# Expert loop of the MoE layer: first trip peeled on the scalar and vector engines with early weight splitting, residual and gate folded into the accumulator, final rows stored per token tile

A Trainium2 kernel in raw Bass, reviewed for correctness before it was run.

## The reference

~~~python
import jax, jax.numpy as jnp
from jax import lax
import numpy as np
D_MODEL = 1024
BATCH = 1
SEQ = 256
DEPTH = 2
D_A = 512
CONV_WIDTH = 3
H_B = 4
DK_B = 128
DV_B = 128
D_BK = H_B * DK_B
D_BV = H_B * DV_B
HGRN_CHUNK = 16
G_C = 4
GC_CH = 128
D_C = G_C * GC_CH
SGU_CHUNK = 128
D_FF = 2816
N_EXPERTS = 8
TOP_K = 2
D_FF_EXPERT = 2816
N_DENSE = (DEPTH + 1) // 2
N_MOE = DEPTH // 2
N_IN = 3 * D_A + 2 * D_BK + 2 * D_BV + 2 * D_C + 3 * D_MODEL
EPS = 1e-6
LB_FLOOR = 1e-30
kernel_name = "hybrid_conv_hgrn2_gmlp_moe_adaln"
def rmsnorm(x, w):
    xf = x.astype(jnp.float32)
    y = xf * lax.rsqrt(jnp.mean(xf * xf, axis=-1, keepdims=True) + EPS)
    return (y * w.astype(jnp.float32)).astype(x.dtype)
def short_conv_mixer(gate_b, gate_c, h, conv_w):
    z = gate_c * h
    seq = z.shape[1]
    zp = jnp.pad(z, ((0, 0), (CONV_WIDTH - 1, 0), (0, 0)))
    y = conv_w[0] * zp[:, CONV_WIDTH - 1:CONV_WIDTH - 1 + seq]
    for k in range(1, CONV_WIDTH):
        y = y + conv_w[k] * zp[:, CONV_WIDTH - 1 - k:CONV_WIDTH - 1 - k + seq]
    return gate_b * y
def hgrn2_mixer(q, f_raw, i, g, lb, norm_w):
    bsz, seq, _ = q.shape
    nc = seq // HGRN_CHUNK
    f32 = jnp.float32
    fr = f_raw.astype(f32)
    lb = lb.astype(f32)
    log_f = jnp.logaddexp(jnp.log(jnp.maximum(lb, LB_FLOOR)), jnp.log1p(-lb) + jax.nn.log_sigmoid(fr))
    k = (1.0 - lb) * jax.nn.sigmoid(-fr)
    qf = jax.nn.silu(q.astype(f32))
    v = i.astype(f32)
    def to_chunks(t, d):
        return t.reshape(bsz, nc, HGRN_CHUNK, H_B, d).transpose(1, 0, 3, 2, 4)
    xs = (to_chunks(qf, DK_B), to_chunks(k, DK_B), to_chunks(v, DV_B), to_chunks(log_f, DK_B))
    causal = jnp.tril(jnp.ones((HGRN_CHUNK, HGRN_CHUNK), dtype=bool))[:, :, None]
    def chunk_step(state, inp):
        qc, kc, vc, lc = inp
        b = jnp.cumsum(lc, axis=2)
        diff = b[:, :, :, None, :] - b[:, :, None, :, :]
        decay = jnp.where(causal, jnp.exp(jnp.where(causal, diff, 0.0)), 0.0)
        scores = jnp.einsum('bhtd,bhsd,bhtsd->bhts', qc, kc, decay)
        o = (jnp.einsum('bhts,bhsv->bhtv', scores, vc)
             + jnp.einsum('bhtd,bhdv->bhtv', qc * jnp.exp(b), state))
        b_last = b[:, :, -1:, :]
        new_state = (jnp.exp(b_last[:, :, 0, :])[..., None] * state
                     + jnp.einsum('bhsd,bhsv->bhdv', kc * jnp.exp(b_last - b), vc))
        return new_state, o
    state0 = jnp.zeros((bsz, H_B, DK_B, DV_B), f32)
    _, o = lax.scan(chunk_step, state0, xs)
    o = o.transpose(1, 0, 3, 2, 4).reshape(bsz, seq, H_B, DV_B)
    o = o * lax.rsqrt(jnp.mean(o * o, axis=-1, keepdims=True) + EPS) * norm_w.astype(f32).reshape(H_B, DV_B)
    o = o.reshape(bsz, seq, D_BV) * jax.nn.silu(g.astype(f32))
    return o.astype(q.dtype)
def chunked_sgu(u, v, norm_w, w_s, b_s):
    bsz, seq, _ = u.shape
    v = rmsnorm(v, norm_w)
    vg = v.reshape(bsz, seq // SGU_CHUNK, SGU_CHUNK, G_C, GC_CH)
    tril = jnp.tril(jnp.ones((SGU_CHUNK, SGU_CHUNK), dtype=w_s.dtype))
    mixed = jnp.einsum('gts,bnsgc->bntgc', w_s * tril, vg) + b_s.T[None, None, :, :, None]
    return u * mixed.reshape(bsz, seq, D_C)
def hybrid_mixer(h, lb, w_in, conv_w, hgrn_norm_w, sgu_norm_w, sgu_w, sgu_b, w_br_a, w_br_b, w_br_c, w_o):
    sizes = (D_A, D_A, D_A, D_BK, D_BK, D_BV, D_BV, D_C, D_C, D_MODEL, D_MODEL, D_MODEL)
    split_idx = np.cumsum(sizes)[:-1].tolist()
    proj = h @ w_in
    (a_b, a_c, a_h, b_q, b_f, b_i, b_g, c_u, c_v, gate_a, gate_b, gate_c) = jnp.split(proj, split_idx, axis=-1)
    y_a = short_conv_mixer(a_b, a_c, a_h, conv_w) @ w_br_a
    y_b = hgrn2_mixer(b_q, b_f, b_i, b_g, lb, hgrn_norm_w) @ w_br_b
    y_c = chunked_sgu(c_u, c_v, sgu_norm_w, sgu_w, sgu_b) @ w_br_c
    merged = jax.nn.sigmoid(gate_a) * y_a + jax.nn.sigmoid(gate_b) * y_b + jax.nn.sigmoid(gate_c) * y_c
    return merged @ w_o
def swiglu(h, w1, w3, w2):
    return (jax.nn.silu(h @ w1) * (h @ w3)) @ w2
def moe_swiglu(h, router_w, router_b, w1, w3, w2):
    logits = (h @ router_w).astype(jnp.float32) + router_b.astype(jnp.float32)
    top_v, top_i = lax.top_k(logits, TOP_K)
    top_p = jax.nn.softmax(top_v, axis=-1)
    gates = jnp.sum(jax.nn.one_hot(top_i, N_EXPERTS, dtype=jnp.float32) * top_p[..., None], axis=-2)
    gates = gates.astype(h.dtype)
    out = jnp.zeros_like(h)
    for e in range(N_EXPERTS):
        out = out + gates[..., e:e + 1] * swiglu(h, w1[e], w3[e], w2[e])
    return out
def setup_inputs(seed: int = 0) -> dict:
    key = jax.random.key(seed)
    ks = jax.random.split(key, 32)
    f32 = jnp.float32
    def nrm(k, shape, scale):
        return jax.random.normal(k, shape, f32) * scale
    return {
        "x": nrm(ks[0], (BATCH, SEQ, D_MODEL), 1.0),
        "c": nrm(ks[1], (BATCH, D_MODEL), 1.0),
        "ada_w": nrm(ks[2], (DEPTH, D_MODEL, 6 * D_MODEL), D_MODEL ** -0.5),
        "ada_b": nrm(ks[3], (DEPTH, 6 * D_MODEL), 0.02),
        "norm_mix_w": 1.0 + nrm(ks[4], (DEPTH, D_MODEL), 0.02),
        "norm_ffn_w": 1.0 + nrm(ks[5], (DEPTH, D_MODEL), 0.02),
        "w_in": nrm(ks[6], (DEPTH, D_MODEL, N_IN), D_MODEL ** -0.5),
        "conv_w": nrm(ks[7], (DEPTH, CONV_WIDTH, D_A), CONV_WIDTH ** -0.5),
        "hgrn_lb_logits": nrm(ks[8], (DEPTH, D_BK), 0.5),
        "hgrn_norm_w": 1.0 + nrm(ks[9], (DEPTH, D_BV), 0.02),
        "sgu_norm_w": 1.0 + nrm(ks[10], (DEPTH, D_C), 0.02),
        "sgu_w": nrm(ks[11], (DEPTH, G_C, SGU_CHUNK, SGU_CHUNK), SGU_CHUNK ** -0.5),
        "sgu_b": 1.0 + nrm(ks[12], (DEPTH, G_C, SGU_CHUNK), 0.1),
        "w_br_a": nrm(ks[13], (DEPTH, D_A, D_MODEL), D_A ** -0.5),
        "w_br_b": nrm(ks[14], (DEPTH, D_BV, D_MODEL), D_BV ** -0.5),
        "w_br_c": nrm(ks[15], (DEPTH, D_C, D_MODEL), D_C ** -0.5),
        "w_o": nrm(ks[16], (DEPTH, D_MODEL, D_MODEL), D_MODEL ** -0.5),
        "ffn_w1": nrm(ks[17], (N_DENSE, D_MODEL, D_FF), D_MODEL ** -0.5),
        "ffn_w3": nrm(ks[18], (N_DENSE, D_MODEL, D_FF), D_MODEL ** -0.5),
        "ffn_w2": nrm(ks[19], (N_DENSE, D_FF, D_MODEL), D_FF ** -0.5),
        "moe_router_w": nrm(ks[20], (N_MOE, D_MODEL, N_EXPERTS), D_MODEL ** -0.5),
        "moe_router_b": nrm(ks[21], (N_MOE, N_EXPERTS), 0.01),
        "moe_w1": nrm(ks[22], (N_MOE, N_EXPERTS, D_MODEL, D_FF_EXPERT), D_MODEL ** -0.5),
        "moe_w3": nrm(ks[23], (N_MOE, N_EXPERTS, D_MODEL, D_FF_EXPERT), D_MODEL ** -0.5),
        "moe_w2": nrm(ks[24], (N_MOE, N_EXPERTS, D_FF_EXPERT, D_MODEL), D_FF_EXPERT ** -0.5),
        "final_norm_w": 1.0 + nrm(ks[25], (D_MODEL,), 0.02),
    }
def reference(x, c, ada_w, ada_b, norm_mix_w, norm_ffn_w, w_in, conv_w, hgrn_lb_logits, hgrn_norm_w,
              sgu_norm_w, sgu_w, sgu_b, w_br_a, w_br_b, w_br_c, w_o, ffn_w1, ffn_w3, ffn_w2,
              moe_router_w, moe_router_b, moe_w1, moe_w3, moe_w2, final_norm_w):
    p = jax.nn.softmax(hgrn_lb_logits.astype(jnp.float32), axis=0)
    lb_all = jnp.clip(jnp.cumsum(p, axis=0) - p[0:1], 0.0, 1.0)
    c_act = jax.nn.silu(c)
    for l in range(DEPTH):
        mod = (c_act @ ada_w[l] + ada_b[l])[:, None, :]
        sh1, sc1, g1, sh2, sc2, g2 = jnp.split(mod, 6, axis=-1)
        h = rmsnorm(x, norm_mix_w[l]) * (1.0 + sc1) + sh1
        x = x + g1 * hybrid_mixer(h, lb_all[l], w_in[l], conv_w[l], hgrn_norm_w[l], sgu_norm_w[l], sgu_w[l],
                                  sgu_b[l], w_br_a[l], w_br_b[l], w_br_c[l], w_o[l])
        h = rmsnorm(x, norm_ffn_w[l]) * (1.0 + sc2) + sh2
        j = l // 2
        if l % 2 == 0:
            ffn = swiglu(h, ffn_w1[j], ffn_w3[j], ffn_w2[j])
        else:
            ffn = moe_swiglu(h, moe_router_w[j], moe_router_b[j], moe_w1[j], moe_w3[j], moe_w2[j])
        x = x + g2 * ffn
    return rmsnorm(x, final_norm_w)
_drawn_inputs = setup_inputs
def setup_inputs(seed=0):
    import zlib
    import numpy as np
    out = dict(_drawn_inputs(seed))
    spreads = {}
    factors = {'hgrn_lb_logits': 3.821,
     'hgrn_norm_w': 14.009,
     'sgu_norm_w': 17.71,
     'moe_router_b': 33.455,
     'final_norm_w': 7.944,
     'norm_ffn_w': 3.29}
    for name, (base, spread) in spreads.items():
        noise = np.random.default_rng([zlib.crc32(name.encode()), seed]).standard_normal(out[name].shape)
        drawn = base * np.exp(spread * noise) if base else spread * noise
        out[name] = __import__('jax').numpy.asarray(drawn.astype(out[name].dtype))
    for name, factor in factors.items():
        out[name] = (out[name] * factor).astype(out[name].dtype)
    return out
~~~

## The kernel before

This version passed the check below.

Parts that the change does not touch are left out, as marked.

~~~python
from contextlib import ExitStack
import concourse.bass as bass
from concourse import mybir
P = 128
F32 = mybir.dt.float32
F32R = mybir.dt.float32r
I32 = mybir.dt.int32
U32 = mybir.dt.uint32
U8 = mybir.dt.uint8
ALU = mybir.AluOpType
ACT = mybir.ActivationFunctionType
AX_X = mybir.AxisListType.X
T = 256
TT = T // P
D = 1024
KD = D // P
HB = 4
FF = 2816
NF = FF // P
NE = 8
DEPTH = 2
EPS = 1e-6
LB_FLOOR = 1e-30
NLEV = 9
CAP = 104
JEX = -(-T // CAP) - 1
REX = (2 * T) // (CAP + 1)
MAXI = NE + REX
COLS = {n: 512 * c for c, n in enumerate(["ab", "ac", "ah", "q", "f", "i", "g", "u", "v"])}
GATE0 = {"a": 4608, "b": 5632, "c": 6656}
NO_LEVEL = [("f", 0), ("f", 1), ("q", 0), ("q", 1), ("i", 1)]
HEAD_GROUPS = ["f", "q", "ab", "ac", "ah", "i", "v", "u", "g"]
BRANCHES = ["a", "c", "b"]
ADA_B, C_ROW, LB_ROW, NA_ROWS = 0, 96, 104, 112
NMIX, NFFN, CONV, HNW, SNW, NB_ROWS = 0, 16, 32, 56, 64, 72
PIECE = 1024
GROUPS = [list(range(4 * g, min(4 * g + 4, NF))) for g in range(-(-NF // 4))]
HID_PIECES = [8 if len(g) == 4 else 4 for g in GROUPS]
HID = sum(HID_PIECES)
NPC = HID + NF
RAW = 11
SPL = 6
AHEAD = SPL - 1
assert NPC % RAW == 0 and NPC % SPL == 0 and NPC % 3 == 0
NADA = 6 * DEPTH
ADA_ORDER = [0, 1, 2, 3, 4, 5, 6, 7, 11, 8, 9, 10]
FFN_ADA = [5, 6, 7, 11]
DOWN_ADA = [8, 9, 10]
DOWN_TAKE = [2, 2, 1, 1, 1, 1] * 3 + [0] * (NF - 18)
assert sum(DOWN_TAKE) == KD * len(DOWN_ADA)
FFN_TAKE = [4, 4] + [3] * 8 + [0]
assert sum(FFN_TAKE) == KD * len(FFN_ADA)
FFN_SUMS = {next(p for p in range(NF // 2) if sum(FFN_TAKE[:p + 1]) >= KD * (n + 1)) + 1: s
            for n, s in enumerate(FFN_ADA)}
G_END = [sum(HID_PIECES[:g + 1]) for g in range(len(GROUPS))]
G_W1 = [G_END[g] - HID_PIECES[g] // 2 for g in range(len(GROUPS))]
GATHER_AT = HID + 8
def low_part(n):
    return ("G", n // 3 + 1) if n % 3 == 2 else ("V", n - n // 3 + (1 if n % 3 < 2 else 0))
LOWS = {"V": 2 * NPC // 3, "G": NPC // 3}
# ... lines 61 to 93 left out
UNITS = unit_plan()
EVENTS = event_plan()
UNIT_AT = {k: n for n, (k, _) in enumerate(UNITS)}
EVENT_AT = {k: n for n, (k, _) in enumerate(EVENTS)}
# ... lines 98 to 112 left out
SIGNAL, NSPLIT = unit_signals()
# ... lines 114 to 153 left out
PIECES = dense_pieces()
RAW0 = len(PIECES)
SPLIT_POS = [pos for pos, p in enumerate(PIECES) if p[0] == "split"]
ADA_POS = [pos for pos, p in enumerate(PIECES) if p[0][0] in ("ada", "ada1")]
MOD_POS = [pos for pos, p in enumerate(PIECES) if p[0][0] == "mod"]
START_ADA = KD * 3 // 2
ADA_DONE = {s: START_ADA + KD * n for n, s in enumerate(s for s in ADA_ORDER if s != 1)}
DIRECT_POS = [pos for pos, p in enumerate(PIECES) if p[0][0] == "down"]
# ... lines 162 to 176 left out
def program(nc, x, c, ada_w, ada_b, norm_mix_w, norm_ffn_w, w_in, conv_w, lb_logits, hgrn_norm_w,
            sgu_norm_w, sgu_w, sgu_b, w_br_a, w_br_b, w_br_c, w_o, ffn_w1, ffn_w3, ffn_w2,
            router_w, router_b, moe_w1, moe_w3, moe_w2, final_norm_w, out):
    W_BR = {"a": w_br_a, "b": w_br_b, "c": w_br_c}
    with ExitStack() as ctx:
        def sb(name, shape, dt=F32):
            return ctx.enter_context(nc.sbuf_tensor(name, shape, dt))
        def sem(name):
            return ctx.enter_context(nc.semaphore(name))
        psU = [ctx.enter_context(nc.psum_tensor(f"psU{i}", [P, 512], F32)) for i in range(4)]
        psA = [ctx.enter_context(nc.psum_tensor(f"psA{i}", [P, 512], F32)) for i in range(4)]
        T_BANKS = [psA[2 * (EVENT_AT["gather0"] % 2) + j] for j in range(2)]
        Y_BANKS = [psA[2 * ((EVENT_AT["gather0"] + 1) % 2) + j] for j in range(2)]
# ... lines 190 to 192 left out
        with ExitStack() as dense:
            hS = dense.enter_context(nc.sbuf_tensor("hS", [P, 2, KD, T], F32R))
            merged = dense.enter_context(nc.sbuf_tensor("merged", [P, KD, T], F32))
# ... lines 196 to 230 left out
        FB, KB, QB, GB, QT, KT, ITOK, AB, AC, AH = (work[:, j, :] for j in range(10))
        VTOK, UB, GS, YB, OSQ, OSD = AB, AC, KB, FB, KT, QT
        hidden0 = work[:, 0:6, :].rearrange("p a b -> p (a b)")[:, 0:NF * T].rearrange("p (f t) -> p f t", t=T)
        xrow = sig[:, :, :].rearrange("p a b -> p (a b)").rearrange("p (t d) -> p t d", t=TT)
        stackA = merged[:, 0, 0:P]
        stackB = merged[:, 1, 0:P]
        wrow = AC.rearrange("p (l g s) -> p l g s", l=DEPTH, g=HB)
        htok = work[:, 0:2, :]
        xtok = work[:, 2:4, :]
        oacc = work[:, 4:6, :]
        ye = work[:, 6, :]
        scf = sc[:, :, :, :].rearrange("p a b c -> p (a b c)")
        gwT = scf[:, 0:2 * T].rearrange("p (a t) -> p a t", t=T)
        sel = scf[:, 2 * T:2 * T + 4 * CAP].rearrange("p (a t s) -> p a t s", a=2, t=TT)
        ada1 = work[:, 9, :]
# ... lines 246 to 287 left out
        s_gw = sem("gate_rows_ready")
        s_items = sem("items_ready")
        s_prob = sem("top2_prob_ready")
        s_zero = sem("expert_buffers_zeroed")
        s_rt = sem("routing_ready")
        s_fin = sem("final_rows_ready")
        s_fst = sem("final_stat_ready")
        s_raw = [sem(f"piece{i}_loaded") for i in range(RAW)]
        s_hi = sem("act_high_parts")
        s_lo = {"V": sem("dve_low_parts"), "G": sem("pool_low_parts")}
        s_used = sem("pieces_used")
        s_silu = sem("hidden_sigmoid_rows")
        s_hrow = sem("hidden_rows_ready")
# ... lines 301 to 329 left out
        def _(sp):
            xr = x[0].rearrange("(t p) d -> p t d", p=P)
            sp.dma_start(xrow, xr).then_inc(s_x, 16)
            tensors = {"ada_w": ada_w, "w_in": w_in, "w_o": w_o, "ffn_w1": ffn_w1, "ffn_w3": ffn_w3, "ffn_w2": ffn_w2,
                       "w_br_a": w_br_a, "w_br_b": w_br_b, "w_br_c": w_br_c}
            ordinal = {pos: n for n, pos in enumerate(SPLIT_POS)}
            ada_n = {pos: n for n, pos in enumerate(ADA_POS)}
            def released(pos):
                use = PIECES[pos][0]
                if use == "split":
                    who, count = LOW[ordinal[pos]]
                    sp.wait_ge(s_lo[who], count)
                elif use[0] in ("ada", "ada1"):
                    sp.wait_ge(s_afree, ada_n[pos] + 1)
                elif use[0] == "mod":
                    sp.wait_ge(s_mpc, use[1] + 1)
                elif use[1] < NF - 1:
                    sp.wait_ge(s_down, use[1] + 1)
                else:
                    sp.wait_ge(s_ev, EVENT_AT["down1"] + 1)
            sp.wait_ge(s_small, 16 * len(stacks))
            for pos, (_, name, l, row, col, cols) in enumerate(PIECES):
                if pos >= RAW:
# ... lines 353 to 355 left out
                sp.dma_start(raw[:, pos % RAW, :].rearrange("p (k n) -> p k n", k=k), src) \
                    .then_inc(s_raw[pos % RAW], 16)
            def item_sources(e):
                w1, w3 = (w[0, bass.ds(e, 1)].rearrange("a d f -> (a d) f") for w in (moe_w1, moe_w3))
# ... lines 360 to 367 left out
            def load_piece(n, k, src):
                slot = (RAW0 + n) % RAW
                sp.dma_start(raw[:, slot, :].rearrange("p (k n) -> p k n", k=k), src).then_inc(s_raw[slot], 16)
            def first_pieces(i, e):
                for n, (k, src) in enumerate(item_sources(e)[:RAW]):
                    sp.lower_ap(src)
                    who, count = low_part(NPC - RAW + n)
                    sp.wait_ge(s_lo[who], (i - 1) * LOWS[who] + (LOW0[who] + count))
                    load_piece(n, k, src)
            def other_pieces(i, e):
                for n, (k, src) in list(enumerate(item_sources(e)))[RAW:]:
                    sp.lower_ap(src)
                    who, count = low_part(n - RAW)
                    sp.wait_ge(s_lo[who], i * LOWS[who] + (LOW0[who] + count))
                    load_piece(n, k, src)
            for n, (k, src) in enumerate(item_sources(0)[:RAW]):
# ... lines 384 to 388 left out
            other_pieces(NE - 1, NE - 1)
            sp.wait_ge(s_items, 1)
            n_items = sp.value_load(nitem[0:1, 0:1], min_val=NE, max_val=MAXI)
            with sp.If(n_items > NE):
                with sp.Fori(NE, n_items) as i:
                    e = sp.value_load(itemi[0:1, bass.ds(i, 1)], min_val=0, max_val=NE - 1)
                    first_pieces(i, e)
                    other_pieces(i, e)
            sp.wait_ge(s_fin, 2)
            sp.dma_start(out[0].rearrange("(t p) d -> p t d", p=P), oacc).then_inc(s_out, 16)
            sp.wait_ge(s_out, 16)
        @block.gpsimd
        def _(pool):
            step = 0
            def link(ins):
                nonlocal step
                step += 1
                ins.then_inc(s_pool, 1)
                pool.wait_ge(s_pool, step)
            pool.memset(ones[:, :], 1.0).then_inc(s_const, 1)
            link(pool.memset(ident[:, :], 0.0))
            pool.affine_select(out=ident[:, :], in_=ident[:, :], compare_op=ALU.not_equal, fill=1.0, base=0,
                               pattern=[[-1, P]], channel_multiplier=1).then_inc(s_const, 1)
            pool.iota(iotas[:, 0, :], pattern=[[0, P]], base=0, channel_multiplier=1).then_inc(s_const, 1)
            pool.iota(iotas[:, 1, :], pattern=[[1, P]], base=0, channel_multiplier=0).then_inc(s_const, 1)
            link(pool.memset(tri[:, :], 1.0))
            pool.affine_select(out=tri[:, :], in_=tri[:, :], compare_op=ALU.is_ge, fill=0.0, base=0,
# ... lines 416 to 422 left out
            pool.iota(ov[:, 1, :], pattern=[[CAP, JEX], [0, NE]], base=CAP, channel_multiplier=0,
                      allow_small_or_imprecise_dtypes=True).then_inc(s_const, 1)
            pool.memset(sc[:, :, :, :], 0.0).then_inc(s_sc, 1)
            def low(n):
                pool.wait_ge(s_hi, n + 1)
                pool.tensor_tensor(split[:, n % SPL, 1, :], raw[:, SPLIT_POS[n] % RAW, :],
                                   split[:, n % SPL, 0, :].bitcast(F32), ALU.subtract).then_inc(s_lo["G"], 1)
            for n in range(NSPLIT):
                if n == (NSPLIT + 2 * NF) // 2:
                    pool.wait_ge(s_ev, EVENT_AT[(0, "o")] + 1)
                    pool.memset(sc[:, :, :, :], 0.0).then_inc(s_sc, 1)
                if LOW[n][0] == "G":
                    low(n)
            pool.wait_ge(s_unit, SIGNAL["mod", 10][1])
            pool.dma_start(fwbc, final_norm_w.rearrange("(a d) -> a d", a=1).to_broadcast([P, D])).then_inc(s_fw, 16)
            pool.wait_ge(s_uD, emptied(UNITS, UNIT_AT[(1, "wo", 3)], "D"))
            pool.memset(oacc, 0.0).then_inc(s_zero, 1)
            pool.memset(ye, 0.0).then_inc(s_zero, 1)
            pool.memset(gwT[:, 0, :], 0.0).then_inc(s_zero, 1)
            pool.wait_ge(s_items, 1)
            n_items = pool.value_load(nitem[0:1, 0:1], min_val=NE, max_val=MAXI)
            with pool.Fori(0, n_items) as i:
                for n in range(NPC):
                    if low_part(n)[0] == "G":
                        pool.wait_ge(s_hi, i * NPC + (NSPLIT + n + 1))
                        slot = (NSPLIT + n) % SPL
                        pool.tensor_tensor(split[:, slot, 1, :], raw[:, (RAW0 + n) % RAW, :],
                                           split[:, slot, 0, :].bitcast(F32), ALU.subtract).then_inc(s_lo["G"], 1)
        @block.tensor
        def _(pe):
            units, events, pieces, direct = [0], [0], [0], [0]
            def open_unit(key):
                n = units[0]
                assert UNITS[n][0] == key, (key, UNITS[n])
                if n >= 4:
                    who = UNITS[n - 4][1]
                    pe.wait_ge(s_uA if who == "A" else s_uD, emptied(UNITS, n - 4, who))
                units[0] += 1
                return psU[n % 4]
# ... lines 462 to 471 left out
            def next_split():
                n = pieces[0]
                pieces[0] += 1
                who, count = LOW[n]
                pe.wait_ge(s_lo[who], count)
                return split[:, n % SPL, 0, :], split[:, n % SPL, 1, :]
            def next_direct():
                pos = DIRECT_POS[direct[0]]
                direct[0] += 1
                pe.wait_ge(s_raw[pos % RAW], 16 * (pos // RAW + 1))
                return raw[:, pos % RAW, :]
            PASSES = ((0, 0), (0, 1), (1, 0))
            def tile(o, w, k, cols, first, end, x=None):
                for wp, hp in PASSES:
                    last = mm(o, w[wp][:, cols:cols + P], (x or hS)[:, hp, k, :], first and (wp, hp) == PASSES[0],
                              end and (wp, hp) == PASSES[-1])
                return last
            def project(key, chunk=None):
                for j in range(2):
                    bank = open_unit(key(j))
                    for q in range(2):
                        w = next_split()
                        for m in range(2):
                            for kk in range(4):
                                if chunk and j == 0 and m == 0:
                                    chunk(4 * q + kk)
                                last = tile(bank[:, m * T:(m + 1) * T], w, 4 * q + kk, kk * 256 + m * P,
                                            q == 0 and m == 0 and kk == 0, q == 1 and kk == 3)
                        last.then_inc(s_used, 1)
                    yield j
            def project_rows(key):
# ... lines 503 to 638 left out
            def dense_ffn():
                for pair in range(NF // 2):
                    banks = [open_unit(("ffn", 2 * pair + m)) for m in range(2)]
                    for which in range(2):
                        for q in range(2):
                            w = next_split()
                            for m in range(2):
                                for kk in range(4):
# ... lines 647 to 649 left out
                                    last = tile(banks[m][:, which * T:(which + 1) * T], w, k, kk * 256 + m * P,
                                                k == 0, k == KD - 1)
                            last.then_inc(s_used, 1)
                    if pair in FFN_SUMS:
                        ada_sum(FFN_SUMS[pair])
# ... lines 655 to 660 left out
                for f in range(NF):
                    w = next_direct()
                    if f % 2 == 0:
                        pe.wait_ge(s_uD, emptied(UNITS, UNIT_AT[("ffn", f + 1)], "D"))
                    for m in range(KD):
                        last = mm(four[m // 2][:, (m % 2) * T:(m % 2 + 1) * T], w[:, m * P:(m + 1) * P],
# ... lines 667 to 690 left out
            pe.transpose(bank[:, 0:NA_ROWS], stackA[0:NA_ROWS, :], ident[0:NA_ROWS, 0:NA_ROWS])
            pe.transpose(bank[:, NA_ROWS:NA_ROWS + NB_ROWS], stackB[0:NB_ROWS, :],
                         ident[0:NB_ROWS, 0:NB_ROWS]).then_inc(s_unit, 1)
            mixer(0)
            dense_ffn()
            mixer(1)
            pe.wait_ge(s_zero, 3)
            pe.wait_ge(s_eA, emptied(EVENTS, EVENT_AT[(1, "norm2")], "A"))
            for half in range(2):
                last = mm(Y_BANKS[half][0:CAP, :], gwT[:, 0, 0:CAP], ye[:, half * 512:(half + 1) * 512], True, True)
            last.then_inc(s_used, 1)
            bank = open_unit("logits")
            for tt in range(TT):
# ... lines 704 to 716 left out
            for key, src in (("htok", merged), ("xtok", xT)):
                for j in range(4):
# ... lines 719 to 723 left out
                    last.then_inc(s_unit, 1)
            pe.wait_ge(s_gw, 1)
            for j in range(2):
                bank = open_unit(("g2", j))
# ... lines 728 to 744 left out
            pe.wait_ge(s_sel, 1)
            pe.wait_ge(s_uA, emptied(UNITS, UNIT_AT[("htok", 3)], "A"))
            turn_gates(open_unit("sel0")).then_inc(s_unit, 1)
            gather(open_event("gather0")).then_inc(s_ev, 1)
            assert (units[0], events[0], pieces[0], direct[0]) == (len(UNITS), len(EVENTS), NSPLIT, len(DIRECT_POS))
            pe.wait_ge(s_uA, emptied(UNITS, len(UNITS), "A"))
            pe.wait_ge(s_items, 1)
            n_items = pe.value_load(nitem[0:1, 0:1], min_val=NE, max_val=MAXI)
            with pe.Fori(0, n_items) as i:
                def piece(n, stationary, outs):
                    who, count = low_part(n)
                    pe.wait_ge(s_lo[who], i * LOWS[who] + (LOW0[who] + count))
                    for xs, ws in ((0, 0), (0, 1), (1, 0)):
                        for o, k, cols, first, end in outs:
# ... lines 759 to 813 left out
        def _(act):
# ... lines 815 to 856 left out
            def norm(l, second):
# ... lines 858 to 871 left out
                for k in range(KD):
# ... lines 873 to 877 left out
                    if k % 2:
                        ins.then_inc(s_hh, 1)
            def half(buf, j):
                return buf[:, j * 512:(j + 1) * 512]
            def mixer(l):
                norm(l, 0)
                if l == 0:
                    for dst, src in more_small:
                        act.dma_start(dst, src).then_inc(s_more, 16)
                for g in HEAD_GROUPS:
                    for j in range(2):
# ... lines 889 to 891 left out
                        if g == "f":
                            act.activation(half(FB, j), bank[:, :], ACT.Sigmoid)
                            act.activation(half(KB, j), bank[:, :], ACT.Sigmoid, scale=-1.0).then_inc(s_uA, 1)
                        elif g in ("q", "g"):
                            act.activation(sig[:, j, :], bank[:, :], ACT.Sigmoid).then_inc(s_sig, 1)
# ... lines 897 to 899 left out
                        else:
                            if g == "u" and j == 0:
                                act.wait_ge(s_y, 3 * l + 1)
                            copy(half({"ab": AB, "ac": AC, "i": ITOK, "u": UB}[g], j), bank[:, :]).then_inc(s_uA, 1)
                        if (g, j) == ("g", 0):
                            banks = event((l, "ostat"))
                            std(half(OSD, 0), banks[0][:, :], P)
                            std(half(OSD, 1), banks[1][:, :], P).then_inc(s_eA, 1)
                        if (g, j) == ("u", 0):
                            banks = event((l, "o"))
                            act.activation(half(OSQ, 0), banks[0][:, :], ACT.Square)
                            act.activation(half(OSQ, 1), banks[1][:, :], ACT.Square).then_inc(s_osq, 1)
                for n, b in enumerate(BRANCHES):
                    for j in range(4):
                        bank = unit((l, "gate" + b, j))
                        if n == 0:
                            act.wait_ge(s_uD, emptied(UNITS, UNIT_AT[(l, "g", 1)], "D"))
                        elif n == 1:
                            act.wait_ge(s_uD, emptied(UNITS, UNIT_AT[(l, "ya", j)], "D"))
                        else:
                            act.wait_ge(s_mg, 8 * l + j + 1)
                        act.activation(sig[:, j, :], bank[:, :], ACT.Sigmoid).then_inc(s_uA, 1)
                        if j == 0:
                            act.wait_ge(s_y, 3 * l + {"a": 1, "c": 2, "b": 3}[b])
                            src = {"a": AH, "c": UB, "b": YB}[b]
                            copy(yS[:, 0, :, :].rearrange("p a b -> p (a b)"), src).then_inc(s_yh, 1)
                high_parts(SIGNAL[l, "gateb", 3][2] + 4 + 4)
                for j in range(4):
# ... lines 928 to 930 left out
                norm(l, 1)
            mixer(0)
            for f in range(NF):
                bank = unit(("ffn", f))
                act.activation(sig[:, f % 4, 0:T], bank[:, 0:T], ACT.Sigmoid).then_inc(s_sig, 1)
            mixer(1)
            act.wait_ge(s_prob, 1)
            act.activation(cur[:, 2:4], cur[:, 0:2], ACT.Sigmoid)
            act.activation(cur[:, 4:6], cur[:, 0:2], ACT.Sigmoid, scale=-1.0).then_inc(s_prob, 1)
            for key, dst in (("htok", htok), ("xtok", xtok)):
                for j in range(4):
                    copy(dst[:, j // 2, (j % 2) * 512:(j % 2 + 1) * 512], unit((key, j))[:, :]).then_inc(s_uA, 1)
            for j in range(2):
                copy(g2bc[:, j * 512:(j + 1) * 512], unit(("g2", j))[:, :]).then_inc(s_uA, 1)
            def tokens(banks):
                for j in range(2):
                    last = copy(xE[:, 0, 4 * j:4 * j + 4, :].rearrange("p a b -> p (a b)"), banks[j][:, 0:4 * CAP])
                last.then_inc(s_xhi, 1)
            def expert_rows():
                for half in range(2):
                    last = copy(ye[0:CAP, half * 512:(half + 1) * 512], Y_BANKS[half][0:CAP, :])
                last.then_inc(s_ye, 1)
            tokens(event("gather0"))
            act.wait_ge(s_items, 1)
            n_items = act.value_load(nitem[0:1, 0:1], min_val=NE, max_val=MAXI)
            with act.Fori(0, n_items) as i:
                def sigmoid_rows(g):
                    width = len(GROUPS[g]) * P
                    act.wait_ge(s_used, i * NPC + (USED0 + G_W1[g]))
                    act.activation(sig[0:CAP, g % 2, 0:width], psU[2 * (g % 2)][0:CAP, 0:width],
                                   ACT.Sigmoid).then_inc(s_silu, 1)
                def tiles_high(g):
                    tiles = GROUPS[g]
                    act.wait_ge(s_turn, i * len(GROUPS) + (g + 1))
                    copy(hidE[:, 0, tiles[0]:tiles[-1] + 1, :].rearrange("p a b -> p (a b)"),
                         T_BANKS[g % 2][:, 0:len(tiles) * CAP]).then_inc(s_hhi, 1)
                for n in range(NPC):
                    pos = RAW0 + n
                    act.wait_ge(s_raw[pos % RAW], i * (16 * NPC // RAW) + 16 * (pos // RAW + 1))
                    act.wait_ge(s_used, i * NPC + (USED0 + n - SPL + 1))
                    copy(split[:, (NSPLIT + n) % SPL, 0, :], raw[:, pos % RAW, :]).then_inc(s_hi, 1)
                    if n == AHEAD:
                        act.wait_ge(s_used, i * NPC + USED0)
                        expert_rows()
                    for g in range(len(GROUPS)):
                        if n == G_W1[g] - 1 + AHEAD:
                            sigmoid_rows(g)
                        if n == (G_END[g + 1] - 1 + AHEAD if g < len(GROUPS) - 1 else HID + AHEAD):
                            tiles_high(g)
                    if n == GATHER_AT - 1 + AHEAD:
                        act.wait_ge(s_gath, i + 1)
                        tokens(psU[0:2])
            act.wait_ge(s_used, n_items * NPC + USED0)
            expert_rows()
            for tt in range(TT):
                act.wait_ge(s_fst, tt + 1)
                act.activation(work[:, 8 + tt, :], oacc[:, tt, :], ACT.Square, accum_out=vst[:, tt:tt + 1]).then_inc(s_a, 1)
                step[0] += 1
                act.wait_ge(s_a, step[0])
                std(vst[:, 2 + tt:3 + tt], vst[:, tt:tt + 1], D).then_inc(s_vst, 1)
        @block.vector
        def _(dve):
# ... lines 993 to 999 left out
            def low_parts(upto):
                for n in range(split_now[0], min(upto, NSPLIT)):
                    if LOW[n][0] == "V":
                        dve.wait_ge(s_hi, n + 1)
                        TTN(split[:, n % SPL, 1, :], raw[:, SPLIT_POS[n] % RAW, :],
                            split[:, n % SPL, 0, :].bitcast(F32), ALU.subtract).then_inc(s_lo["V"], 1)
                split_now[0] = max(split_now[0], min(upto, NSPLIT))
            def unit(key):
# ... lines 1008 to 1011 left out
                if used:
                    low_parts(upto)
                dve.wait_ge(s_used if kind == "used" else s_unit, count)
                return psU[UNIT_AT[key] % 4]
            def unit_done(key):
                dve.wait_ge(s_uD, emptied(UNITS, UNIT_AT[key], "D"))
            def event(key):
                n = EVENT_AT[key]
                dve.wait_ge(s_ev, n + 1)
                return psA[2 * (n % 2)], psA[2 * (n % 2) + 1]
            TTN, TS, STT = dve.tensor_tensor, dve.tensor_scalar, dve.scalar_tensor_tensor
            BV = NA_ROWS
# ... lines 1024 to 1041 left out
            TTN(lbs[:, 1, 1, :], vecs[:, LB_ROW + HB:LB_ROW + 2 * HB], vecs[:, LB_ROW:LB_ROW + HB],
                ALU.subtract).then_inc(s_lbsig, 1)
            link(dve.memset(lbs[:, 0, 1, :], 1.0))
            link(dve.memset(lbs[:, 0, 2, :], LB_FLOOR))
# ... lines 1046 to 1150 left out
            def mixer(l):
# ... lines 1152 to 1270 left out
                for n, b in enumerate(BRANCHES):
# ... lines 1272 to 1275 left out
                    for j in range(4):
# ... lines 1277 to 1281 left out
                        else:
                            TTN(sig[:, j, :], sig[:, j, :], bank[:, :], ALU.mult).then_inc(s_uD, 1)
                            unit_done((l, "y" + b, j))
                            if n == 2:
                                dve.wait_ge(s_mg, 8 * l + j + 1)
                            TTN(m, m, sig[:, j, :], ALU.add).then_inc(s_mg, 1)
                            if n == 2 and j:
                                merged_low(j - 1)
# ... lines 1290 to 1340 left out
                        ins.then_inc(s_eD, 1)
                    else:
                        link(ins)
            settle()
            dve.wait_ge(s_eD, emptied(EVENTS, EVENT_AT["down1"], "D"))
            mixer(1)
            iota8 = small[:, 8:16]
            def pair(row):
                return route[:, row, :].rearrange("p (t e) -> p t e", t=TT)
            SEL, LG, ONE, TWO, GATE, POS, IDX, TMP, CNT = 0, 1, 2, 3, 4, 5, 6, 7, 11
            bank = unit("logits")
            TTN(pair(LG), bank[:, 0:2 * NE].rearrange("p (t e) -> p t e", t=TT),
                rtb[:, :].rearrange("p (a e) -> p a e", a=1).to_broadcast([P, TT, NE]), ALU.add).then_inc(s_uD, 1)
            unit_done("logits")
            for tt in range(TT):
                link(dve.max(mx8[:, tt, :], route[:, LG, tt * NE:(tt + 1) * NE]))
            settle()
            TTN(cur[:, 0:2], mx8[:, :, 0], mx8[:, :, 1], ALU.subtract).then_inc(s_prob, 1)
            for tt in range(TT):
                link(dve.max_index(ix8[:, tt, :], mx8[:, tt, :], route[:, LG, tt * NE:(tt + 1) * NE]))
# ... lines 1361 to 1367 left out
            settle()
            TTN(route[:, SEL, :], route[:, ONE, :], route[:, TWO, :], ALU.add).then_inc(s_rt, 1)
            dve.wait_ge(s_prob, 2)
            for tt in range(TT):
# ... lines 1372 to 1383 left out
            NO = NE * JEX
# ... lines 1385 to 1407 left out
            settle()
            dve.tensor_copy(itemi[:, :], items[:, :, 0]).then_inc(s_items, 1)
            both = route[:, GATE:POS + 1, :].rearrange("p r (t e) -> p (r t) e", t=TT)
            picked = route[:, TMP:TMP + 3, :].rearrange("p r e -> p (r e)")[:, 0:4 * NE] \
                .rearrange("p (r e) -> p r e", e=NE)
            hot = route[:, 10, 0:NE]
            def select(row, last):
                if last is not None:
                    dve.wait_ge(s_sel, last)
                link(dve.tensor_copy(cur[:, 6:8], row))
                settle()
                link(TS(hot, iota8, cur[:, 6:7], None, ALU.is_equal))
                settle()
# ... lines 1421 to 1430 left out
                    if tt == 0:
                        link(ins)
                ins.then_inc(s_sel, 1)
            for ch in range(KD):
                ins = TS(g2col[:, ch * P:(ch + 1) * P], ones[:, :], mod[:, 1, 40 + ch:41 + ch], None, ALU.mult)
            ins.then_inc(s_gw, 1)
            select(items[:, 0, :], None)
            bank = unit("sel0")
            dve.tensor_copy(gwT[0:CAP, 1, :], bank[0:CAP, 0:T]).then_inc(s_gate, 1)
            def tokens_low(banks):
                for j in range(2):
                    x_hi, x_lo = (xE[:, part, 4 * j:4 * j + 4, :].rearrange("p a b -> p (a b)") for part in range(2))
                    last = TTN(x_lo, banks[j][:, 0:4 * CAP], x_hi.bitcast(F32), ALU.subtract)
                last.then_inc(s_xlo, 1)
            dve.wait_ge(s_xhi, 1)
            tokens_low(event("gather0"))
            dve.wait_ge(s_zero, 3)
            dve.wait_ge(s_items, 1)
            n_items = dve.value_load(nitem[0:1, 0:1], min_val=NE, max_val=MAXI)
            before = step[0]
            STEPS = len(GROUPS) + 9
            with dve.Fori(0, n_items) as i:
                n_link = [0]
                def ilink(ins):
                    n_link[0] += 1
                    ins.then_inc(s_v, 1)
                def isettle():
                    dve.wait_ge(s_v, i * STEPS + (before + n_link[0]))
                link, settle = ilink, isettle
                def hidden_rows(g):
                    width = len(GROUPS[g]) * P
                    one = psU[2 * (g % 2)][0:CAP, 0:width]
                    three = psU[2 * (g % 2) + 1][0:CAP, 0:width]
                    dve.wait_ge(s_silu, i * len(GROUPS) + (g + 1))
                    s = sig[0:CAP, g % 2, 0:width]
                    link(TTN(s, s, one, ALU.mult))
                    dve.wait_ge(s_used, i * NPC + (USED0 + G_END[g]))
                    settle()
                    TTN(sig[0:CAP, 2 + g % 2, 0:width], s, three, ALU.mult).then_inc(s_hrow, 1)
                def tiles_low(g):
                    tiles = GROUPS[g]
                    dve.wait_ge(s_hhi, i * len(GROUPS) + (g + 1))
                    h_hi, h_lo = (hidE[:, part, tiles[0]:tiles[-1] + 1, :].rearrange("p a b -> p (a b)")
                                  for part in range(2))
                    TTN(h_lo, T_BANKS[g % 2][:, 0:len(tiles) * CAP], h_hi.bitcast(F32), ALU.subtract).then_inc(s_hlo, 1)
                def add_rows(j):
                    dve.wait_ge(s_sct, i * 5 + (j + 1))
                    o = oacc[:, j // 2, (j % 2) * 512:(j % 2 + 1) * 512]
                    TTN(o, o, psU[j][:, :], ALU.add).then_inc(s_add, 1)
                LAST = len(GROUPS) - 1
                for n in range(NPC):
                    if low_part(n)[0] == "V":
                        dve.wait_ge(s_hi, i * NPC + (NSPLIT + n + 1))
                        slot = (NSPLIT + n) % SPL
                        TTN(split[:, slot, 1, :], raw[:, (RAW0 + n) % RAW, :], split[:, slot, 0, :].bitcast(F32),
                            ALU.subtract).then_inc(s_lo["V"], 1)
                    for g in range(len(GROUPS)):
                        if n == G_END[g] + 3:
                            hidden_rows(g)
                        if n == (G_END[g + 1] if g < LAST else HID + 1) + 3:
                            tiles_low(g)
                    if n == G_END[0] + 5:
                        select(items[:, bass.ds(i + 1, 1), :].rearrange("p a b -> p (a b)"), i + 1)
                    if n == HID + 3:
                        for j in range(2):
                            add_rows(j)
                    if n == HID + 4:
                        for j in range(2, 4):
                            add_rows(j)
                        dve.wait_ge(s_add, i * 4 + 4)
                        link(dve.tensor_copy(gwT[0:CAP, 0, :], gwT[0:CAP, 1, :]))
                        settle()
                        dve.wait_ge(s_sct, i * 5 + 5)
                        dve.tensor_copy(gwT[0:CAP, 1, :], psU[0][0:CAP, 0:T]).then_inc(s_gate, 1)
                    if n == GATHER_AT + 4:
                        dve.wait_ge(s_xhi, i + 2)
                        tokens_low(psU[0:2])
                assert n_link[0] == STEPS, n_link
            dve.wait_ge(s_v, n_items * STEPS + before)
            for j in range(4):
                dve.wait_ge(s_sct, n_items * 5 + (j + 1))
                o = oacc[:, j // 2, (j % 2) * 512:(j % 2 + 1) * 512]
                TTN(o, o, psU[j][:, :], ALU.add).then_inc(s_add, 1)
            dve.wait_ge(s_add, n_items * 4 + 4)
            dve.wait_ge(s_uA, emptied(UNITS, len(UNITS), "A"))
            dve.wait_ge(s_fw, 16)
            for tt in range(TT):
                TTN(oacc[:, tt, :], oacc[:, tt, :], g2bc, ALU.mult).then_inc(s_gw, 1)
            for tt in range(TT):
                dve.wait_ge(s_gw, 2 + tt)
                TTN(oacc[:, tt, :], oacc[:, tt, :], xtok[:, tt, :], ALU.add).then_inc(s_fst, 1)
            for tt in range(TT):
                dve.wait_ge(s_vst, 2 * TT + tt + 1)
                dve.reciprocal(vst[:, 4 + tt:5 + tt], vst[:, 2 + tt:3 + tt]).then_inc(s_gw, 1)
                dve.wait_ge(s_gw, 4 + tt)
                STT(oacc[:, tt, :], oacc[:, tt, :], vst[:, 4 + tt:5 + tt], fwbc, ALU.mult,
                    ALU.mult).then_inc(s_fin, 1)
_INS = ["x", "c", "ada_w", "ada_b", "norm_mix_w", "norm_ffn_w", "w_in", "conv_w", "hgrn_lb_logits", "hgrn_norm_w",
        "sgu_norm_w", "sgu_w", "sgu_b", "w_br_a", "w_br_b", "w_br_c", "w_o", "ffn_w1", "ffn_w3", "ffn_w2",
        "moe_router_w", "moe_router_b", "moe_w1", "moe_w3", "moe_w2", "final_norm_w"]
def kernel(**inputs):
# ... lines 1532 to 1537 left out
    for name in _INS:
        a = _np.ascontiguousarray(inputs[name])
        arrays[f"in_{name}_dram"] = a
        args.append(nc.dram_tensor(f"in_{name}_dram", a.shape, _mybir.dt.from_np(a.dtype), kind="ExternalInput").ap())
    o = nc.dram_tensor("out_0_dram", (1, T, D), F32, kind="ExternalOutput").ap()
# ... lines 1543 to 1546 left out
~~~

## The change

The change shortens the serial stretch around the routing step and the tail of the kernel. The scalar and vector engines split the first expert pieces before the routing work, so the first item is peeled out of their dynamic loops. The residual rows are copied straight into `oacc`, and each expert's rows are multiplied by the g2 gate as the vector engine moves them out of PSUM. The closing multiply and add passes disappear, each token tile is squared as soon as its own sums are complete, and each is stored as soon as its own rows are normalised.

~~~diff
--- before.py
+++ after.py
@@ -235,9 +235,8 @@
         stackA = merged[:, 0, 0:P]
         stackB = merged[:, 1, 0:P]
         wrow = AC.rearrange("p (l g s) -> p l g s", l=DEPTH, g=HB)
         htok = work[:, 0:2, :]
-        xtok = work[:, 2:4, :]
         oacc = work[:, 4:6, :]
         ye = work[:, 6, :]
         scf = sc[:, :, :, :].rearrange("p a b c -> p (a b c)")
         gwT = scf[:, 0:2 * T].rearrange("p (a t) -> p a t", t=T)
@@ -290,9 +289,8 @@
         s_prob = sem("top2_prob_ready")
         s_zero = sem("expert_buffers_zeroed")
         s_rt = sem("routing_ready")
         s_fin = sem("final_rows_ready")
-        s_fst = sem("final_stat_ready")
         s_raw = [sem(f"piece{i}_loaded") for i in range(RAW)]
         s_hi = sem("act_high_parts")
         s_lo = {"V": sem("dve_low_parts"), "G": sem("pool_low_parts")}
         s_used = sem("pieces_used")
@@ -393,11 +391,12 @@
                 with sp.Fori(NE, n_items) as i:
                     e = sp.value_load(itemi[0:1, bass.ds(i, 1)], min_val=0, max_val=NE - 1)
                     first_pieces(i, e)
                     other_pieces(i, e)
-            sp.wait_ge(s_fin, 2)
-            sp.dma_start(out[0].rearrange("(t p) d -> p t d", p=P), oacc).then_inc(s_out, 16)
-            sp.wait_ge(s_out, 16)
+            for tt in range(TT):
+                sp.wait_ge(s_fin, tt + 1)
+                sp.dma_start(out[0, tt * P:(tt + 1) * P, :], oacc[:, tt, :]).then_inc(s_out, 16)
+            sp.wait_ge(s_out, 16 * TT)
         @block.gpsimd
         def _(pool):
             step = 0
             def link(ins):
@@ -435,9 +434,8 @@
                     low(n)
             pool.wait_ge(s_unit, SIGNAL["mod", 10][1])
             pool.dma_start(fwbc, final_norm_w.rearrange("(a d) -> a d", a=1).to_broadcast([P, D])).then_inc(s_fw, 16)
             pool.wait_ge(s_uD, emptied(UNITS, UNIT_AT[(1, "wo", 3)], "D"))
-            pool.memset(oacc, 0.0).then_inc(s_zero, 1)
             pool.memset(ye, 0.0).then_inc(s_zero, 1)
             pool.memset(gwT[:, 0, :], 0.0).then_inc(s_zero, 1)
             pool.wait_ge(s_items, 1)
             n_items = pool.value_load(nitem[0:1, 0:1], min_val=NE, max_val=MAXI)
@@ -693,9 +691,9 @@
                          ident[0:NB_ROWS, 0:NB_ROWS]).then_inc(s_unit, 1)
             mixer(0)
             dense_ffn()
             mixer(1)
-            pe.wait_ge(s_zero, 3)
+            pe.wait_ge(s_zero, 2)
             pe.wait_ge(s_eA, emptied(EVENTS, EVENT_AT[(1, "norm2")], "A"))
             for half in range(2):
                 last = mm(Y_BANKS[half][0:CAP, :], gwT[:, 0, 0:CAP], ye[:, half * 512:(half + 1) * 512], True, True)
             last.then_inc(s_used, 1)
@@ -933,28 +931,31 @@
             for f in range(NF):
                 bank = unit(("ffn", f))
                 act.activation(sig[:, f % 4, 0:T], bank[:, 0:T], ACT.Sigmoid).then_inc(s_sig, 1)
             mixer(1)
+            def item_high(i, n):
+                pos = RAW0 + n
+                act.wait_ge(s_raw[pos % RAW], i * (16 * NPC // RAW) + 16 * (pos // RAW + 1))
+                act.wait_ge(s_used, i * NPC + (USED0 + n - SPL + 1))
+                copy(split[:, (NSPLIT + n) % SPL, 0, :], raw[:, pos % RAW, :]).then_inc(s_hi, 1)
+            for n in range(SPL):
+                item_high(0, n)
             act.wait_ge(s_prob, 1)
             act.activation(cur[:, 2:4], cur[:, 0:2], ACT.Sigmoid)
             act.activation(cur[:, 4:6], cur[:, 0:2], ACT.Sigmoid, scale=-1.0).then_inc(s_prob, 1)
-            for key, dst in (("htok", htok), ("xtok", xtok)):
+            for key, dst in (("htok", htok), ("xtok", oacc)):
                 for j in range(4):
                     copy(dst[:, j // 2, (j % 2) * 512:(j % 2 + 1) * 512], unit((key, j))[:, :]).then_inc(s_uA, 1)
             for j in range(2):
                 copy(g2bc[:, j * 512:(j + 1) * 512], unit(("g2", j))[:, :]).then_inc(s_uA, 1)
             def tokens(banks):
                 for j in range(2):
                     last = copy(xE[:, 0, 4 * j:4 * j + 4, :].rearrange("p a b -> p (a b)"), banks[j][:, 0:4 * CAP])
                 last.then_inc(s_xhi, 1)
-            def expert_rows():
-                for half in range(2):
-                    last = copy(ye[0:CAP, half * 512:(half + 1) * 512], Y_BANKS[half][0:CAP, :])
-                last.then_inc(s_ye, 1)
             tokens(event("gather0"))
             act.wait_ge(s_items, 1)
             n_items = act.value_load(nitem[0:1, 0:1], min_val=NE, max_val=MAXI)
-            with act.Fori(0, n_items) as i:
+            def item(i, first):
                 def sigmoid_rows(g):
                     width = len(GROUPS[g]) * P
                     act.wait_ge(s_used, i * NPC + (USED0 + G_W1[g]))
                     act.activation(sig[0:CAP, g % 2, 0:width], psU[2 * (g % 2)][0:CAP, 0:width],
@@ -964,27 +965,23 @@
                     act.wait_ge(s_turn, i * len(GROUPS) + (g + 1))
                     copy(hidE[:, 0, tiles[0]:tiles[-1] + 1, :].rearrange("p a b -> p (a b)"),
                          T_BANKS[g % 2][:, 0:len(tiles) * CAP]).then_inc(s_hhi, 1)
                 for n in range(NPC):
-                    pos = RAW0 + n
-                    act.wait_ge(s_raw[pos % RAW], i * (16 * NPC // RAW) + 16 * (pos // RAW + 1))
-                    act.wait_ge(s_used, i * NPC + (USED0 + n - SPL + 1))
-                    copy(split[:, (NSPLIT + n) % SPL, 0, :], raw[:, pos % RAW, :]).then_inc(s_hi, 1)
-                    if n == AHEAD:
-                        act.wait_ge(s_used, i * NPC + USED0)
-                        expert_rows()
+                    if n >= first:
+                        item_high(i, n)
                     for g in range(len(GROUPS)):
                         if n == G_W1[g] - 1 + AHEAD:
                             sigmoid_rows(g)
                         if n == (G_END[g + 1] - 1 + AHEAD if g < len(GROUPS) - 1 else HID + AHEAD):
                             tiles_high(g)
                     if n == GATHER_AT - 1 + AHEAD:
                         act.wait_ge(s_gath, i + 1)
                         tokens(psU[0:2])
-            act.wait_ge(s_used, n_items * NPC + USED0)
-            expert_rows()
+            item(0, SPL)
+            with act.Fori(1, n_items) as i:
+                item(i, 0)
             for tt in range(TT):
-                act.wait_ge(s_fst, tt + 1)
+                act.wait_ge(s_add, n_items * 4 + (2 * tt + 2))
                 act.activation(work[:, 8 + tt, :], oacc[:, tt, :], ACT.Square, accum_out=vst[:, tt:tt + 1]).then_inc(s_a, 1)
                 step[0] += 1
                 act.wait_ge(s_a, step[0])
                 std(vst[:, 2 + tt:3 + tt], vst[:, tt:tt + 1], D).then_inc(s_vst, 1)
@@ -1343,8 +1340,16 @@
                         link(ins)
             settle()
             dve.wait_ge(s_eD, emptied(EVENTS, EVENT_AT["down1"], "D"))
             mixer(1)
+            def item_low(i, n):
+                if low_part(n)[0] == "V":
+                    dve.wait_ge(s_hi, i * NPC + (NSPLIT + n + 1))
+                    slot = (NSPLIT + n) % SPL
+                    TTN(split[:, slot, 1, :], raw[:, (RAW0 + n) % RAW, :], split[:, slot, 0, :].bitcast(F32),
+                        ALU.subtract).then_inc(s_lo["V"], 1)
+            for n in range(SPL - 2):
+                item_low(0, n)
             iota8 = small[:, 8:16]
             def pair(row):
                 return route[:, row, :].rearrange("p (t e) -> p t e", t=TT)
             SEL, LG, ONE, TWO, GATE, POS, IDX, TMP, CNT = 0, 1, 2, 3, 4, 5, 6, 7, 11
@@ -1410,9 +1415,9 @@
             both = route[:, GATE:POS + 1, :].rearrange("p r (t e) -> p (r t) e", t=TT)
             picked = route[:, TMP:TMP + 3, :].rearrange("p r e -> p (r e)")[:, 0:4 * NE] \
                 .rearrange("p (r e) -> p r e", e=NE)
             hot = route[:, 10, 0:NE]
-            def select(row, last):
+            def select(row, last, link, settle):
                 if last is not None:
                     dve.wait_ge(s_sel, last)
                 link(dve.tensor_copy(cur[:, 6:8], row))
                 settle()
@@ -1433,40 +1438,45 @@
                 ins.then_inc(s_sel, 1)
             for ch in range(KD):
                 ins = TS(g2col[:, ch * P:(ch + 1) * P], ones[:, :], mod[:, 1, 40 + ch:41 + ch], None, ALU.mult)
             ins.then_inc(s_gw, 1)
-            select(items[:, 0, :], None)
+            select(items[:, 0, :], None, link, settle)
             bank = unit("sel0")
             dve.tensor_copy(gwT[0:CAP, 1, :], bank[0:CAP, 0:T]).then_inc(s_gate, 1)
             def tokens_low(banks):
                 for j in range(2):
                     x_hi, x_lo = (xE[:, part, 4 * j:4 * j + 4, :].rearrange("p a b -> p (a b)") for part in range(2))
                     last = TTN(x_lo, banks[j][:, 0:4 * CAP], x_hi.bitcast(F32), ALU.subtract)
                 last.then_inc(s_xlo, 1)
+            def expert_rows():
+                for part in range(2):
+                    o = slice(part * 512, (part + 1) * 512)
+                    last = TTN(ye[0:CAP, o], Y_BANKS[part][0:CAP, :], g2bc[0:CAP, o], ALU.mult)
+                last.then_inc(s_ye, 1)
+            dve.wait_ge(s_uA, emptied(UNITS, len(UNITS), "A"))
             dve.wait_ge(s_xhi, 1)
             tokens_low(event("gather0"))
-            dve.wait_ge(s_zero, 3)
+            dve.wait_ge(s_zero, 2)
             dve.wait_ge(s_items, 1)
             n_items = dve.value_load(nitem[0:1, 0:1], min_val=NE, max_val=MAXI)
             before = step[0]
             STEPS = len(GROUPS) + 9
-            with dve.Fori(0, n_items) as i:
+            def item(i, first):
                 n_link = [0]
                 def ilink(ins):
                     n_link[0] += 1
                     ins.then_inc(s_v, 1)
                 def isettle():
                     dve.wait_ge(s_v, i * STEPS + (before + n_link[0]))
-                link, settle = ilink, isettle
                 def hidden_rows(g):
                     width = len(GROUPS[g]) * P
                     one = psU[2 * (g % 2)][0:CAP, 0:width]
                     three = psU[2 * (g % 2) + 1][0:CAP, 0:width]
                     dve.wait_ge(s_silu, i * len(GROUPS) + (g + 1))
                     s = sig[0:CAP, g % 2, 0:width]
-                    link(TTN(s, s, one, ALU.mult))
+                    ilink(TTN(s, s, one, ALU.mult))
                     dve.wait_ge(s_used, i * NPC + (USED0 + G_END[g]))
-                    settle()
+                    isettle()
                     TTN(sig[0:CAP, 2 + g % 2, 0:width], s, three, ALU.mult).then_inc(s_hrow, 1)
                 def tiles_low(g):
                     tiles = GROUPS[g]
                     dve.wait_ge(s_hhi, i * len(GROUPS) + (g + 1))
@@ -1478,52 +1488,50 @@
                     o = oacc[:, j // 2, (j % 2) * 512:(j % 2 + 1) * 512]
                     TTN(o, o, psU[j][:, :], ALU.add).then_inc(s_add, 1)
                 LAST = len(GROUPS) - 1
                 for n in range(NPC):
-                    if low_part(n)[0] == "V":
-                        dve.wait_ge(s_hi, i * NPC + (NSPLIT + n + 1))
-                        slot = (NSPLIT + n) % SPL
-                        TTN(split[:, slot, 1, :], raw[:, (RAW0 + n) % RAW, :], split[:, slot, 0, :].bitcast(F32),
-                            ALU.subtract).then_inc(s_lo["V"], 1)
+                    if n >= first:
+                        item_low(i, n)
+                    if n == AHEAD - 1:
+                        dve.wait_ge(s_used, i * NPC + USED0)
+                        expert_rows()
                     for g in range(len(GROUPS)):
                         if n == G_END[g] + 3:
                             hidden_rows(g)
                         if n == (G_END[g + 1] if g < LAST else HID + 1) + 3:
                             tiles_low(g)
                     if n == G_END[0] + 5:
-                        select(items[:, bass.ds(i + 1, 1), :].rearrange("p a b -> p (a b)"), i + 1)
+                        select(items[:, bass.ds(i + 1, 1), :].rearrange("p a b -> p (a b)"), i + 1, ilink, isettle)
                     if n == HID + 3:
                         for j in range(2):
                             add_rows(j)
                     if n == HID + 4:
                         for j in range(2, 4):
                             add_rows(j)
                         dve.wait_ge(s_add, i * 4 + 4)
-                        link(dve.tensor_copy(gwT[0:CAP, 0, :], gwT[0:CAP, 1, :]))
-                        settle()
+                        ilink(dve.tensor_copy(gwT[0:CAP, 0, :], gwT[0:CAP, 1, :]))
+                        isettle()
                         dve.wait_ge(s_sct, i * 5 + 5)
                         dve.tensor_copy(gwT[0:CAP, 1, :], psU[0][0:CAP, 0:T]).then_inc(s_gate, 1)
                     if n == GATHER_AT + 4:
                         dve.wait_ge(s_xhi, i + 2)
                         tokens_low(psU[0:2])
                 assert n_link[0] == STEPS, n_link
+            item(0, SPL - 2)
+            with dve.Fori(1, n_items) as i:
+                item(i, 0)
             dve.wait_ge(s_v, n_items * STEPS + before)
+            dve.wait_ge(s_used, n_items * NPC + USED0)
+            expert_rows()
             for j in range(4):
                 dve.wait_ge(s_sct, n_items * 5 + (j + 1))
                 o = oacc[:, j // 2, (j % 2) * 512:(j % 2 + 1) * 512]
                 TTN(o, o, psU[j][:, :], ALU.add).then_inc(s_add, 1)
-            dve.wait_ge(s_add, n_items * 4 + 4)
-            dve.wait_ge(s_uA, emptied(UNITS, len(UNITS), "A"))
             dve.wait_ge(s_fw, 16)
-            for tt in range(TT):
-                TTN(oacc[:, tt, :], oacc[:, tt, :], g2bc, ALU.mult).then_inc(s_gw, 1)
-            for tt in range(TT):
-                dve.wait_ge(s_gw, 2 + tt)
-                TTN(oacc[:, tt, :], oacc[:, tt, :], xtok[:, tt, :], ALU.add).then_inc(s_fst, 1)
             for tt in range(TT):
                 dve.wait_ge(s_vst, 2 * TT + tt + 1)
                 dve.reciprocal(vst[:, 4 + tt:5 + tt], vst[:, 2 + tt:3 + tt]).then_inc(s_gw, 1)
-                dve.wait_ge(s_gw, 4 + tt)
+                dve.wait_ge(s_gw, 2 + tt)
                 STT(oacc[:, tt, :], oacc[:, tt, :], vst[:, 4 + tt:5 + tt], fwbc, ALU.mult,
                     ALU.mult).then_inc(s_fin, 1)
 _INS = ["x", "c", "ada_w", "ada_b", "norm_mix_w", "norm_ffn_w", "w_in", "conv_w", "hgrn_lb_logits", "hgrn_norm_w",
         "sgu_norm_w", "sgu_w", "sgu_b", "w_br_a", "w_br_b", "w_br_c", "w_o", "ffn_w1", "ffn_w3", "ffn_w2",
~~~

## The check

The check is the build for the chip, then a run in the instruction-level simulator with its race detector on. The run must end, and the outputs must be finite and agree with the reference within bounds. The ways it can end:

A. it passes
B. a data race: two accesses to the same memory (SBUF, PSUM or DRAM) that nothing orders, a PSUM bank conflict among them
C. a semaphore race: a wait that different increments can meet, or an increment or clear that is not ordered with a wait and can change what the wait sees
D. deadlock or hang: instructions wait on each other for ever, whether the build finds the cycle, the simulator stops, or the run times out
E. NaN or inf turns up in an output or on the way
F. wrong values: finite, but they differ from the reference by more than the check allows
G. a read of memory that was never written or still holds another tile's data, or an access out of bounds
H. the build refuses the kernel: no space, an operand or instruction that the hardware rules do not allow, or a check of the builder such as low-precision accumulation
I. the chip stops the program with an error

## The review, before the run

**Early high parts on the scalar engine.** `item_high(0, n)` for n = 0..5 now precedes `act.wait_ge(s_prob, 1)`.
- Its highest wait is `USED0 + 5 - SPL + 1 = USED0`. Since the old `expert_rows` read the dummy product after waiting for `USED0`, that count must include the dummy matmul.
- The dummy needs `s_zero` at 2 and the norm2 evacuation. Pool and the scalar engine's own `mixer(1)` supply these, and neither depends on routing.
- The raw loads need only the low parts of dense pieces, which must be finished before the `wo` units of layer 1. No cycle forms.
- All six split slots are rewritten only after the matching `s_used` count.

**Early low parts on the vector engine.** `range(SPL - 2)` emits n = 0, 1, 3; n = 2 belongs to Pool. `item(0, SPL - 2)` resumes at 4, so nothing is skipped or repeated. `s_lo["V"]` advances by 1, 2, 3 over its base, as `low_part` predicts. `s_hi` carries the ordering against both the raw load and the old slot reader.

**Loop counts.** The peeled call uses i = 0 and the loop is `Fori(1, n_items)` with n_items at least 8. Pool and TensorE still run `Fori(0, n_items)`. Every wait is a formula in i, so the totals agree. `STEPS` is 6 + 9 = 15: six from `hidden_rows`, one `gwT` copy, and the remainder from `select`. `select` now receives `ilink, isettle` explicitly, which replaces the former rebinding of `link`. `before` is taken after the first `select`. Integer indices to `bass.ds` already occur in `item_sources(0)`.

**`ye` and `Y_BANKS`.** The writer of `ye` is now the vector engine, at n = 4.
- `dve.wait_ge(s_used, i * NPC + USED0)` covers the previous item's last down matmul and the earlier scatter's read of `ye`.
- At i = 0 it covers the dummy, and `s_zero` at 2 covers Pool's memsets.
- Later writes to `Y_BANKS` follow `s_ye`, or V low parts issued after `expert_rows`.
- `s_ye` rises once per item plus once after the loop, as before.
- The wait cannot hang. Work TensorE needs to finish item i-1 was issued by the vector engine in that item or before it, the latest being the low part of n = 64, inside `NPC`.
- The multiply has one PSUM input and one SBUF input. The Trainium skill's PSUM page allows VectorE at most one tensor input from PSUM.

**`oacc` and `g2bc`.** The xtok copies fill both token tiles, 2 × 1024 columns, so dropping the zero memset leaves no unwritten bytes. `work[:, 4:6]` was already reserved from the end of layer 1's `wo`. The vector engine waits for `emptied(UNITS, len(UNITS), "A")` before its first use of either buffer. That wait needs g2, whose source `g2col` is signalled earlier, so it is satisfiable.

**Numerics.** x + Σ gate·(g2·y) equals x + g2·Σ gate·y. The first scatter still multiplies zeros.

**Tail.** The last adds bring `s_add` to 4·n_items + 4. Waits at +2 and +4 match tiles 0 and 1. The vector engine's in-place normalisation waits on `s_vst`, which follows that chain. `s_gw` stands at 1 after `g2col`, so reciprocals make it 2 and 3, matching `2 + tt`. The final scatter into `psU[0:2]` follows `s_ye`; the vector engine sends it after `tokens_low`, which waited for `s_xhi`, so both readers of the old gather are covered.

**Output.** Each store waits `tt + 1` on `s_fin` and reads a disjoint half of `oacc`. The only wait on `s_out` is the full 32. The Trainium skill's DMA page warns of two in-flight transfers filling one count, which bites only on an intermediate wait.

**Least trusted place.** The `ye` handover deserves the least trust: its TensorE waits on `s_ye` are not shown, and the producing engine changed. The vector engine's program order still dominates what TensorE needs.

Chances: A 88%, B 4%, C 1%, D 3%, E 0.5%, F 1.5%, G 0.5%, H 1%, I 0.5%.

Forecast: A

## The result

The version passed the check.

## Which parts matter

Each of these was run through the same check:

- the change without its part at lines 239 to 439 (from `xtok = work[:, 2:4, :]`) of the kernel before: failed with a data race ("RaceCondition: Single-core race (core 0) / READ(sc) without proper synchronization with prior op WRITE(sc) which is Pool instruction #193, but this READ is only synchronized with Pool instructions through #192. / Prior Instruction I-2130 :  PL Memset out=[dt.float32@sc_set:[[1536, 128], [1, 256]]] mode=Const constant=0  update:S[expert_buffers_zeroed]++1")

## Why

**Zeroed buffers and their count.** The run with a part left out decides this place. The full change deletes `pool.memset(oacc, 0.0).then_inc(s_zero, 1)` and lowers both waits from 3 to 2. Pool then raises `s_zero` twice, for `ye` and for `gwT[:, 0, :]`, so a wait of 2 covers both memsets.

With the part from `xtok = work[:, 2:4, :]` to line 439 left out, the `oacc` memset stays and counts as 1. `ye` is then 2 and `gwT` is 3, while `pe.wait_ge(s_zero, 2)` remains.

The detector's report fits those numbers. It names a READ of `sc` that is ordered only through Pool #192, and a Memset of 256 elements per partition that raises `expert_buffers_zeroed` as #193. `gwT` is a view of `sc` and T is 256. The message does not name the reader. The dummy matmul, which reads `gwT[:, 0, 0:CAP]` right after that wait, is the evident one.

**Initial value of `oacc`.** The memset can go because the scalar engine's copies now fill `oacc`. Four units of 512 columns, `dst[:, j // 2, (j % 2) * 512:...]`, cover both token tiles. The first `add_rows` comes after `dve.wait_ge(s_uA, emptied(UNITS, len(UNITS), "A"))`. Removing the memset but keeping a separate `xtok` would have left the mixer's old values in `oacc` at the first add, since `work[:, 4:6, :]` is also `QT` and `KT` (not run).

**Peeled pieces.** `low_part` gives n = 2 and n = 5 to Pool, so `range(SPL - 2)` makes the vector engine do 0, 1 and 3, and `item(0, SPL - 2)` resumes at 4. On the scalar engine `range(SPL)` does 0 to 5 and `item(0, SPL)` resumes at 6. A start value that disagreed with the early range would repeat or skip a piece and shift `s_hi` or `s_lo["V"]` against its waits (not run).

**Handover of `ye`.** The vector engine now writes `ye` at n = AHEAD - 1 = 4, after `dve.wait_ge(s_used, i * NPC + USED0)`. That count covers the matmuls into `Y_BANKS`. The scatter that read the old `ye` is covered by the vector engine's own earlier waits on `s_sct` in `add_rows`.

The vector engine issues all its low parts of the previous item before this wait, so the wait holds back no piece that the previous item needs. The last call after the loop waits `n_items * NPC + USED0`.

**Gate.** `g2bc` is read inside the loop now, so the `s_uA` wait moved ahead of it. `dve.wait_ge(s_xhi, 1)` also follows the g2 copies in the scalar engine's code order. Whether it alone would suffice was not run.

**Tail counts.** Each item adds 4 to `s_add`, so the scalar engine's waits at `n_items * 4 + 2` and `+ 4` match the end of each token tile. With two multiplies gone, `s_gw` is 1 after `g2col` and the reciprocals make it 2 and 3, which `2 + tt` asks for. Keeping `4 + tt` would have waited for a value never reached (not run). `s_fin` at 1 and 2 releases two stores from disjoint halves, and `16 * TT` is the full count.

**Numbers.** x + Σ gate·(g2·y) is the old sum regrouped, and the pass shows that the different rounding stays within bounds.

**Not settled.** Only one part was left out and rerun. TensorE's own waits on `s_ye` lie in lines left out, so the `ye` handover rests on the pass and the visible half.

## On a chip

No chip run is shown. The Trainium skill's page on PSUM says two engines on one bank and quadrant at once raise an error, so moving the `Y_BANKS` read to the vector engine rests on the `s_used` and `s_ye` ordering as the simulator modelled it. Nothing shown measures whether the early splitting or the split stores save time.

## The review in hindsight

The forecast was right, and the tail and peeling counts were worked with real numbers: resumption at n = 4, `s_add` at +2 and +4, `s_gw` at 2 and 3. Those steps carried the conclusion.

One step was thinner than it should have been. "The dummy needs `s_zero` at 2" and "it covers the dummy, and `s_zero` at 2 covers Pool's memsets" are true, but the increments were not counted in the text. The left-out run shows that the wait has no slack for an extra increment: with the `oacc` memset kept, a wait of 2 stops at `ye` and leaves `gwT` unordered. Listing Pool's two remaining `then_inc(s_zero, 1)` lines would have closed it.

The review tied the old scatter's read of `ye` to the `s_used` wait. The visible code orders it more directly through the `s_sct` waits in `add_rows`. Naming the `ye` handover as least trusted was fair, since its TensorE side was not visible.

## What to carry to other kernels

When a change removes one producer from a counted semaphore, recount every increment in program order and check every wait: where one engine raises the count in order, a threshold one too low covers the earlier producers and can leave the last one racing. In the run above, the lowered wait with the removed memset put back did just that. Deleting an initialising write and lowering its wait have to travel together, along with the write that replaces it.
